# First column pair reworked: A12 product added straight from PSUM, row tiles rehomed over five buffers, part saves moved between queues, split order changed

A Trainium2 kernel in raw Bass, reviewed for correctness before it was run.

## The reference

~~~python
import math
import jax, jax.numpy as jnp
from jax import lax
import numpy as np
D_MODEL = 2048
BATCH = 1
SEQ = 1024
DEPTH = 1
CHUNK = 64
D_MIX = D_MODEL
EPS = 1e-6
A_WIDTH = D_MIX // 4
A_GROUPS = 4
A_GDIM = A_WIDTH // A_GROUPS
A_BLOCK = 128
B_HEAD_DIM = 64
B_HEADS = (D_MIX // 2) // B_HEAD_DIM
B_KV_HEADS = 4
B_GQA = B_HEADS // B_KV_HEADS
B_WIDTH = B_HEADS * B_HEAD_DIM
B_KV_WIDTH = B_KV_HEADS * B_HEAD_DIM
WINDOW = 128
WIN_CHUNKS = WINDOW // CHUNK
BAND = WIN_CHUNKS * CHUNK
C_WIDTH = D_MIX - A_WIDTH - B_WIDTH
POOL_SIZES = (2, 4, 8, 16)
C_GROUPS = 4
C_GDIM = C_WIDTH // C_GROUPS
REL_BUCKETS = 32
REL_MAX_DIST = 128
IN_SIZES = (A_WIDTH, A_WIDTH, A_WIDTH,
            B_WIDTH, B_KV_WIDTH, B_KV_WIDTH, B_WIDTH,
            C_WIDTH, C_WIDTH)
D_IN = A_WIDTH * 3 + B_WIDTH * 2 + B_KV_WIDTH * 2 + C_WIDTH * 2
kernel_name = "hybrid_gmlp_swa_pool_streaming_encoder"
def _split_points():
    pts, acc = [], 0
    for s in IN_SIZES[:-1]:
        acc += s
        pts.append(acc)
    return pts
def _rmsnorm(x, g):
    x32 = x.astype(jnp.float32)
    y = x32 * lax.rsqrt(jnp.mean(x32 * x32, axis=-1, keepdims=True) + EPS)
    return (y * g.astype(jnp.float32)).astype(x.dtype)
def _layernorm(x, g, b):
    x32 = x.astype(jnp.float32)
    mu = jnp.mean(x32, axis=-1, keepdims=True)
    var = jnp.mean(jnp.square(x32 - mu), axis=-1, keepdims=True)
    y = (x32 - mu) * lax.rsqrt(var + EPS)
    return (y * g.astype(jnp.float32) + b.astype(jnp.float32)).astype(x.dtype)
def _t5_buckets(rel):
    nb = REL_BUCKETS // 2
    ret = (rel > 0).astype(np.int32) * nb
    n = np.abs(rel)
    max_exact = nb // 2
    large = max_exact + (np.log(np.maximum(n, 1).astype(np.float32) / max_exact)
                         / np.float32(math.log(REL_MAX_DIST / max_exact))
                         * (nb - max_exact)).astype(np.int32)
    large = np.minimum(large, nb - 1)
    return (ret + np.where(n < max_exact, n, large)).astype(np.int32)
def _spatial_gating(u, v, ln_g, ln_b, w_s, b_s):
    B, S, _ = u.shape
    u = jax.nn.gelu(u, approximate=False)
    v = _layernorm(jax.nn.gelu(v, approximate=False), ln_g, ln_b)
    v = v.reshape(B, S // A_BLOCK, A_BLOCK, A_GROUPS, A_GDIM)
    pos = np.arange(A_BLOCK) // CHUNK
    mask = jnp.asarray(pos[None, :] <= pos[:, None], dtype=w_s.dtype)
    mixed = jnp.einsum('gij,bnjgd->bnigd', w_s * mask[None], v)
    mixed = mixed + jnp.transpose(b_s)[None, None, :, :, None]
    return u * mixed.reshape(B, S, A_WIDTH)
def _band(t, n_chunks):
    B, S, H, D = t.shape
    pad = (WIN_CHUNKS - 1) * CHUNK
    tp = jnp.pad(t, ((0, 0), (pad, 0), (0, 0), (0, 0)))
    tp = tp.reshape(B, n_chunks + WIN_CHUNKS - 1, CHUNK, H, D)
    return jnp.concatenate([tp[:, i:i + n_chunks] for i in range(WIN_CHUNKS)], axis=2)
def _swa_sink_attention(q, k, v, sinks, rel_bias):
    B, S, _ = q.shape
    nC = S // CHUNK
    qb = q.reshape(B, nC, CHUNK, B_KV_HEADS, B_GQA, B_HEAD_DIM)
    kb = _band(k.reshape(B, S, B_KV_HEADS, B_HEAD_DIM), nC)
    vb = _band(v.reshape(B, S, B_KV_HEADS, B_HEAD_DIM), nC)
    logits = jnp.einsum('bcqkgd,bcjkd->bckgqj', qb, kb).astype(jnp.float32)
    logits = logits * (1.0 / math.sqrt(B_HEAD_DIM))
    qi = np.arange(CHUNK)[:, None]
    kj = np.arange(BAND)[None, :]
    buckets = _t5_buckets(kj - (WIN_CHUNKS - 1) * CHUNK - qi)
    bias = jnp.transpose(rel_bias.astype(jnp.float32)[buckets], (2, 0, 1))
    logits = logits + bias.reshape(B_KV_HEADS, B_GQA, CHUNK, BAND)[None, None]
    key_chunk = jnp.arange(nC)[:, None] - (WIN_CHUNKS - 1) + (jnp.arange(BAND) // CHUNK)[None, :]
    valid = (key_chunk >= 0)[None, :, None, None, None, :]
    logits = jnp.where(valid, logits, jnp.float32(-1e30))
    sink = sinks.astype(jnp.float32).reshape(B_KV_HEADS, B_GQA)[None, None, :, :, None, None]
    m = jnp.maximum(jnp.max(logits, axis=-1, keepdims=True), sink)
    p = jnp.exp(logits - m)
    p = p / (jnp.sum(p, axis=-1, keepdims=True) + jnp.exp(sink - m))
    out = jnp.einsum('bckgqj,bcjkd->bcqkgd', p.astype(v.dtype), vb)
    return out.reshape(B, S, B_WIDTH)
def _multiscale_pool(xc, w_pool, scale):
    B, S, _ = xc.shape
    xg = xc.reshape(B, S, C_GROUPS, C_GDIM).astype(jnp.float32)
    cs = jnp.pad(lax.cumsum(xg, axis=1), ((0, 0), (1, 0), (0, 0), (0, 0)))
    t = jnp.arange(1, S + 1, dtype=jnp.float32)
    outs = []
    for g, w in enumerate(POOL_SIZES):
        c = cs[:, :, g]
        upper = c[:, 1:]
        lower = jnp.pad(c, ((0, 0), (w - 1, 0), (0, 0)))[:, :S]
        cnt = jnp.minimum(t, jnp.float32(w))[None, :, None]
        outs.append((upper - lower) / cnt - xg[:, :, g])
    pooled = jnp.stack(outs, axis=2).astype(xc.dtype)
    y = jnp.einsum('bsgd,gde->bsge', pooled, w_pool).reshape(B, S, C_WIDTH)
    return y * scale
def setup_inputs(seed: int = 0) -> dict:
    key = jax.random.key(seed)
    ks = jax.random.split(key, 13)
    f32 = jnp.float32
    n = lambda k, shape: jax.random.normal(k, shape, dtype=f32)
    return {
        "x": n(ks[0], (BATCH, SEQ, D_MODEL)),
        "norm_g": 1.0 + 0.1 * n(ks[1], (DEPTH, D_MODEL)),
        "w_in": n(ks[2], (DEPTH, D_MODEL, D_IN)) * D_MODEL ** -0.5,
        "a_ln_g": 1.0 + 0.1 * n(ks[3], (DEPTH, A_WIDTH)),
        "a_ln_b": 0.1 * n(ks[4], (DEPTH, A_WIDTH)),
        "a_w_s": n(ks[5], (DEPTH, A_GROUPS, A_BLOCK, A_BLOCK)) * A_BLOCK ** -0.5,
        "a_b_s": 1.0 + 0.1 * n(ks[6], (DEPTH, A_GROUPS, A_BLOCK)),
        "b_sinks": n(ks[7], (DEPTH, B_HEADS)),
        "rel_bias": 0.5 * n(ks[8], (REL_BUCKETS, B_HEADS)),
        "c_w_pool": n(ks[9], (DEPTH, C_GROUPS, C_GDIM, C_GDIM)) * C_GDIM ** -0.5,
        "c_scale": 1.0 + 0.1 * n(ks[10], (DEPTH, C_WIDTH)),
        "w_out": n(ks[11], (DEPTH, D_MIX, D_MODEL)) * D_MIX ** -0.5,
        "final_g": 1.0 + 0.1 * n(ks[12], (D_MODEL,)),
    }
def reference(x, norm_g, w_in, a_ln_g, a_ln_b, a_w_s, a_b_s, b_sinks, rel_bias,
              c_w_pool, c_scale, w_out, final_g):
    pts = _split_points()
    for l in range(DEPTH):
        h = _rmsnorm(x, norm_g[l])
        proj = jnp.einsum('bsd,de->bse', h, w_in[l])
        ua, va, ga, q, k, v, gb, xc, gc = jnp.split(proj, pts, axis=-1)
        ya = _spatial_gating(ua, va, a_ln_g[l], a_ln_b[l], a_w_s[l], a_b_s[l])
        yb = _swa_sink_attention(q, k, v, b_sinks[l], rel_bias)
        yc = _multiscale_pool(xc, c_w_pool[l], c_scale[l])
        mix = jnp.concatenate([ya * jax.nn.silu(ga),
                               yb * jax.nn.silu(gb),
                               yc * jax.nn.silu(gc)], axis=-1)
        x = x + jnp.einsum('bse,ed->bsd', mix, w_out[l])
    return _rmsnorm(x, final_g)
_drawn_inputs = setup_inputs
def setup_inputs(seed=0):
    import zlib
    import numpy as np
    out = dict(_drawn_inputs(seed))
    spreads = {}
    factors = {'a_ln_g': 3.791,
     'a_ln_b': 3.707,
     'a_b_s': 2.991,
     'b_sinks': 33.159,
     'rel_bias': 3.246,
     'c_scale': 2.752}
    for name, (base, spread) in spreads.items():
        noise = np.random.default_rng([zlib.crc32(name.encode()), seed]).standard_normal(out[name].shape)
        drawn = base * np.exp(spread * noise) if base else spread * noise
        out[name] = __import__('jax').numpy.asarray(drawn.astype(out[name].dtype))
    for name, factor in factors.items():
        out[name] = (out[name] * factor).astype(out[name].dtype)
    return out
~~~

## The kernel before

This version passed the check below.

Parts that the change does not touch are left out, as marked.

~~~python
import math
from contextlib import ExitStack
import numpy as np
import concourse.bass as bass
from concourse import mybir
ALU = mybir.AluOpType
ACT = mybir.ActivationFunctionType
AX = mybir.AxisListType
F32 = mybir.dt.float32
F32R = mybir.dt.float32r
P = 128
SEQ, D = 1024, 2048
HALVES = 2
HS = SEQ // HALVES
ST = HS // P
KT = D // P
CHUNK = 64
HEADS, KV_HEADS, DH = 16, 4, 64
EPS = 1e-6
REL_BUCKETS, REL_MAX_DIST = 32, 128
COLS = 256
REL = 192
WINDOW = 3 * CHUNK
POOLS = (2, 4, 8, 16)
HIST = 16
GW = 2048
PAIRS = 7
PAIR_F, PAIR_TA, PAIR_TB, PAIR_C, PAIR_A, PAIR_O = range(6)
PRODUCTS = 7
STEPS = 2 * PRODUCTS
CHUNKS = PAIRS * STEPS
TOTAL = CHUNKS
Q_A12, Q_A11, Q_S2, Q_S1, Q_S4, Q_S3, Q_A22 = range(PRODUCTS)
B11, B12, B21, B22 = range(4)
KB = KT // 2
WARM_UP = 16
S_SLOTS = 8
EARLY = (Q_A12, Q_A11, Q_S2, Q_S1, Q_S4, Q_S3, Q_A22)
LATE = (Q_A11, Q_S2, Q_S3, Q_S1, Q_S4, Q_A12, Q_A22)
FIRST = (Q_A11, Q_A12, Q_S3, Q_S2, Q_S1, Q_S4, Q_A22)
ORDERS = (FIRST, EARLY, LATE, LATE, EARLY, EARLY, EARLY)
def step(p, g):
    return STEPS * p + g
def early(p):
    return ORDERS[p] is not LATE
FIRST_BLOCKS = ((B11, B21, B12),) + tuple((B21, B11, B12) if early(p) else (B11, B12, B22) for p in range(1, PAIRS))
BUFS = [(0, 1, 2)]
# ... lines 48 to 50 left out
ROLE_LOADS = ((2, 2, 2),) + tuple((3, 1, 2) if early(p) else (1, 1, 2) for p in range(1, PAIRS))
ROLE = ((0, 1, 1, 1, 2, 0, 1),) + tuple((0, 1, 1, 2, 0, 2, 1) if early(p) else (0, 0, 1, 1, 2, 2, 0)
                                        for p in range(1, PAIRS))
RAW_LOAD = ((1, 1, 0, 0, 0, 2, 0),) + tuple((1, 1, 0, 0, 2, 0, 0) if early(p) else (1, 0, 0, 0, 1, 2, 0)
                                            for p in range(1, PAIRS))
SUMS = tuple({4: 3, 5: 4, 6: 1, 7: 2, 10: 5, 11: 6, 12: 7, 13: 8} if early(p) else
             {2: 2, 3: 4, 4: 1, 5: 3, 6: 5, 7: 6, 12: 7, 13: 8} for p in range(PAIRS))
SUMS = ({4: 1, 5: 2, 6: 3, 7: 4, 8: 5, 9: 6, 12: 7, 13: 8},) + SUMS[1:]
def loaded(p, role, k):
    n = k
    for before in range(p):
        for r in range(3):
            if BUFS[before][r] == BUFS[p][role]:
                n += ROLE_LOADS[before][r]
    return 16 * (n - (1 if BUFS[p][role] == BUFS[0][0] else 0))
ADDS = ({Q_A11: 0, Q_A12: 0, Q_S3: 0, Q_S2: 1, Q_S1: 2, Q_S4: 1, Q_A22: 1},) + tuple(
    {Q_A12: 1 if p >= PAIR_O or not early(p) else 0, Q_A11: 1 if early(p) else 0, Q_S2: 1, Q_S1: 2,
     Q_S4: 1, Q_S3: 2 if early(p) else 1, Q_A22: 1} for p in range(1, PAIRS))
def added(p, q, st):
    n = sum(ST * sum(ADDS[b].values()) for b in range(p))
    for k in ORDERS[p]:
        if k == q:
            return n + ADDS[p][q] * (st + 1)
        n += ST * ADDS[p][k]
def first_copies(p, st):
    return ST * sum(1 for b in range(p) if early(b) and b < PAIR_O) + st + 1
def p1_copies(p, st):
    return ST * sum(1 if early(b) else 2 for b in range(p)) + (1 if early(p) else 2) * (st + 1)
def u_copies(p, st):
    return ST * sum(1 for b in range(p) if early(b)) + st + 1
PIECES = 32
PIECE_AT = tuple(step(PAIR_TA, 8) + m for m in range(16)) + tuple(step(PAIR_TB, 11) + m for m in range(16))
PIECE_OF = {t: m for m, t in enumerate(PIECE_AT)}
def piece(m):
    return m // 16, m // 8 % 2, 4 * (m // 16) + m % 8 // 2, m % 2
POOL_AT = step(PAIR_A, 0)
POOL_UNITS = ((0, 0), (0, 1), (1, 0), (1, 1), (0, 2), (0, 3), (1, 2), (1, 3))
SCALE_A22 = {4: (0, 1, 2, 3), 5: (4, 5, 6, 7)}
SUM_S3 = {3: (0, 1, 2, 3), 4: (4, 5, 6, 7)}
SUM_S2 = {5: (0, 1, 2, 3), 6: (4, 5, 6, 7)}
SUM_S1 = {7: (0, 1, 2, 3), 8: (4, 5, 6, 7)}
SUM_S4 = {9: (0, 1, 2, 3), 10: (4, 5, 6, 7)}
ROW_TILES = HALVES * ST
ROWS_LOADED = {5: 0, 6: 1, 7: 2, 8: 3, 9: 4, 11: 5, 13: 6, 15: 7}
AT_ROOT = (10, 17)
AT_ROWS = (12, 19)
AT_KV = (13, 18)
AT_TURN = (14, 19)
AT_TABLE = 15
AT_GELU = (13, 18)
AT_STATS = (14, 19)
AT_NORM = ((15, 16), (19, 20))
AT_SGU = ((17, 18), (20, 21))
SAVED_EARLY = 4
K_1 = (0, 2, 4, 6, 12, 14, 8, 10)
K_2 = (1, 3, 5, 7, 13, 15, 9, 11)
def s2(n):
    return STEPS + n
M_ORDER = (0, 1, 2, 3, 4, 5, 6, 7, 12, 13, 14, 15, 9, 11, 8, 10)
JOBS = (
# ... lines 111 to 118 left out
STAGES = 6
ITEMS = {"m": 1, "s": 3, "t": 2}
# ... lines 121 to 135 left out
STORED = stage_table()
# ... lines 137 to 149 left out
def build(nc, x, x_t, w_b, norm_g, ln_g, ln_b, w_s, b_s, sinks, rel_bias, one_hot, inv_count, w_pool,
          c_scale, final_g, out):
    table = nc.dram_tensor("rel_table", [CHUNK, HEADS, REL], F32).ap()
    x_parts = nc.dram_tensor("x_parts", [PRODUCTS, KB, P, 2, HS], F32).ap()
    m_parts = nc.dram_tensor("m_parts", [PRODUCTS, KB, P, 2, HS], F32).ap()
    k_second = nc.dram_tensor("k_second", [2, P, SEQ], F32).ap()
    v_second = nc.dram_tensor("v_second", [P, HALVES * ST, P], F32).ap()
    mixed_dram = nc.dram_tensor("mixed_dram", [HALVES, P, ST, 512], F32).ap()
    with ExitStack() as ctx:
        base = (nc.sbuf_base + 31) // 32 * 32
        arena_floats = 55360
        arena = ctx.enter_context(nc.sbuf_tensor("arena", [P, arena_floats], F32))
# ... lines 162 to 169 left out
        def sb(name, shape, dt=F32):
            return ctx.enter_context(nc.sbuf_tensor(name, shape, dt))
        def psum(name):
            return ctx.enter_context(nc.psum_tensor(name, [P, 512], F32))
        def sem(name):
            return ctx.enter_context(nc.semaphore(name))
# ... lines 176 to 231 left out
                   "a21": [quad("xc0", at_ln), quad("xc1", at_k + 8 * kb)],
                   "a22": [quad(f"xd{h}", at_k + 4 * h * kb) for h in range(2)]}
        a11, a12, a21, a22 = ([x_quads[name][r // 4][:, r % 4, :] for r in range(KB)]
                              for name in ("a11", "a12", "a21", "a22"))
        row_homes = (at_stage, at_ln, at_k + 8 * kb, at_x1, at_x1 + 4 * kb)
        row_buffers = [place(f"rows{i}", [P, D], offset=home) for i, home in enumerate(row_homes)]
        row_tile = [row_buffers[max(t - ST + 1, 0)] for t in range(ROW_TILES)]
        kv = (y11[PAIR_F], y21[PAIR_F])
        va = (y12[PAIR_F], y22[PAIR_F])
        stage_c = place("stage_c", [P, 4, HS], F32R, offset=at_b[3])
        stages = (stage[:, 0:2, :], stage[:, 2:4, :], stage_b[:, 0:2, :], stage_b[:, 2:4, :],
                  stage_c[:, 0:2, :], stage_c[:, 2:4, :])
        q_tiles = ((y11[PAIR_TA], y21[PAIR_TA]), (y12[PAIR_TB], y22[PAIR_TB]))
# ... lines 245 to 290 left out
        GATES = ((step(PAIR_TA, 10), y12[PAIR_TA], rstd_row[0], ACT.Silu), (step(PAIR_TA, 12), y22[PAIR_TA], rstd_row[1], ACT.Silu),
# ... lines 292 to 295 left out
        GATE_FROM = ((PAIR_TA, Q_S4), (PAIR_TA, Q_S3), (PAIR_TB, Q_A12), (PAIR_TB, Q_A22), (PAIR_C, Q_A12), (PAIR_C, Q_A22),
# ... lines 297 to 316 left out
        T = [psum(f"t_bank{i}") for i in range(2)]
        N = [psum(f"n_bank{i}") for i in range(4)]
        e_banks = ctx.enter_context(nc.psum_tensor("e_bank", [P, 2, 512], F32))
        E = [e_banks[:, i, :] for i in range(2)]
        PT_bank, O_bank = T[0], T[1]
        SGU_BANKS = ((E[0], E[1], E[0], E[1]), (T[0], T[1], E[0], E[1]))
# ... lines 323 to 351 left out
        mixed_saved, mixed_loaded = sem("mixed_saved"), [sem(f"mixed_loaded{h}") for h in range(HALVES)]
        sums_made, s_hi_done, s_lo_done = sem("sums_made"), sem("s_hi_done"), sem("s_lo_done")
        stored = [sem(f"stored{i}") for i in range(STAGES)]
        s_loaded = [sem(f"s_loaded{i}") for i in range(S_SLOTS)]
        s_free = sem("s_free")
        w_loaded = [[sem(f"w_loaded{b}{c}") for c in range(2)] for b in range(3)]
        w_summed, y11_summed, y21_summed = sem("w_summed"), sem("y11_summed"), sem("y21_summed")
        first_copied, p1_copied, u_copied = sem("first_copied"), sem("p1_copied"), sem("u_copied")
        y_added = sem("y_added")
        y_scaled_t, y_gated = sem("y_scaled_t"), sem("y_gated")
        pool_in, pool_ready, c_done, a_done = sem("pool_in"), sem("pool_ready"), sem("c_done"), sem("a_done")
        first_res_loaded, res_loaded, res_added = sem("first_res_loaded"), sem("res_loaded"), sem("res_added")
        final_g_loaded = sem("final_g_loaded")
# ... lines 365 to 371 left out
        def wait_weights(eng, J, part):
# ... lines 373 to 376 left out
            if j in SUMS[p]:
                eng.wait_ge(w_summed, 8 * p + SUMS[p][j])
            else:
                role = ROLE[p][j // 2]
# ... lines 381 to 392 left out
        def _(sp):
            def load_first(n, part):
                sp.dma_start(Wb[BUFS[0][0]][n][:, 512 * part:512 * part + 512],
                             w_b[0, FIRST_BLOCKS[0][0], n, :, 512 * part:512 * part + 512]
                             ).then_inc(first_loaded[4 * n + part], 16)
            def load_a11(r):
                sp.dma_start(a11[r][:], x_t[0, r]).then_inc(a11_loaded[r], 16)
            def load_quad(name, h, done):
# ... lines 401 to 403 left out
            def save_early(n):
                for k in range(4):
                    q, i, hi, lo = first_slot(n, k)
                    sp.wait_ge(f_lo_done, first_index(n, k))
                    sp.dma_start(x_parts[q, i].rearrange("p h s -> p (h s)"),
                                 s_ring[:, i, :, :].bitcast(F32).rearrange("p h s -> p (h s)")).then_inc(f_saved[i], 16)
            def load_rows(t):
                if t == 0:
                    sp.wait_ge(f_lo_done, 20)
                elif t < ST:
                    sp.wait_ge(rows_squared, t)
                elif t < ST + 2:
                    sp.wait_ge(f_lo_done, 40)
                else:
                    sp.wait_ge(s4_made, KB)
                sp.dma_start(row_tile[t][:], x[P * t:P * t + P, :]).then_inc(rows_loaded[max(t - ST + 1, 0)], 16)
            def rows(a, n):
                return bass.AP(a.tensor, 0, [[0, P], [1, n]])
            def load_constants():
                for dst, src in ((rel_sb[:], rel_bias), (one_hot_sb[:], one_hot), (sink_sb[:], rows(sinks, HEADS)),
                                 (inv_sb[:].rearrange("p g i -> p (g i)"), rows(inv_count, 4 * HIST)),
                                 (w_pool_sb[:].rearrange("p g i -> p (g i)"), w_pool), (c_scale_sb[:], c_scale)):
                    sp.dma_start(dst, src).then_inc(consts_loaded, 16)
            def load_layer_constants():
                sp.wait_ge(rows_squared, 5)
                for dst, src in ((ln_g_sb[:], rows(ln_g, 512)), (ln_b_sb[:], rows(ln_b, 512)),
                                 (w_s_sb[:].rearrange("p g i -> p (g i)"), w_s),
                                 (b_s_sb[:].rearrange("p g i -> p (g i)"), rows(b_s, 512))):
                    sp.dma_start(dst, src).then_inc(ln_loaded, 16)
            def save_table():
                sp.wait_ge(table_copied, 1)
# ... lines 435 to 585 left out
            def result_loads(n):
# ... lines 587 to 598 left out
                if n == STEPS * PAIR_A + 13:
                    sp.wait_ge(a_done, 1)
                    sp.dma_start(y11[PAIR_O][:], x_rows(0, 0)).then_inc(first_res_loaded, 16)
                if n == STEPS * PAIR_O + 2:
                    sp.wait_ge(a_done, 2)
                    sp.dma_start(final_g_sb[:], rows(final_g, D)).then_inc(final_g_loaded, 16)
                if n == STEPS * PAIR_O + 8:
                    sp.dma_start(y11[PAIR_O + 1][:], x_rows(0, 2)).then_inc(first_res_loaded, 16)
                if p >= PAIR_O:
                    i = 3 * (p - PAIR_O)
# ... lines 609 to 611 left out
                                sp.wait_ge(res_added, i + k)
                            sp.dma_start(residual[:], x_rows(m, 2 * (p - PAIR_O) + c)).then_inc(res_loaded, 16)
            sp.dma_start(norm_g_sb[:], norm_g).then_inc(norm_g_loaded, 16)
            load_a11(0)
            load_first(0, 0)
            for r in range(1, KB):
                load_first(r // 4, r % 4)
                load_a11(r)
            second, third = BUFS[0][1:]
            load_w(second, 0, FIRST_BLOCKS[0][1], 0)
            load_quad("a12", 0, a12_loaded)
            save_early(0)
            load_w(second, 0, FIRST_BLOCKS[0][1], 1)
            load_quad("a12", 1, a12_loaded)
            for n in range(CHUNKS):
                J = n
                save_jobs(J)
                if n < SAVED_EARLY - 1:
                    save_early(n + 1)
                if n < 2:
                    load_w(third, 0, FIRST_BLOCKS[0][2], n)
                    load_quad("a21", n, a21_loaded)
                if n in (2, 3):
                    load_quad("a22", n - 2, a22_loaded)
                pair_loads(n)
                if n in ROWS_LOADED:
                    load_rows(ROWS_LOADED[n])
                if n == 6:
                    load_constants()
                if n == AT_TABLE + 2:
                    save_table()
                if n == 10:
                    load_layer_constants()
                if n == 18:
                    sp.wait_ge(table_stored, 16)
                    sp.wait_ge(rows_squared, 6)
                    load_bias(0)
                for half in range(HALVES):
# ... lines 650 to 676 left out
        def _(pool):
# ... lines 678 to 682 left out
            def save_first(n):
                for k in range(4):
                    q, i, hi, lo = first_slot(n, k)
                    pool.wait_ge(f_lo_done, first_index(n, k))
                    pool.dma_start(x_parts[q, i].rearrange("p h s -> p (h s)"),
                                   s_ring[:, i, :, :].bitcast(F32).rearrange("p h s -> p (h s)")).then_inc(f_saved_late[i], 16)
            pool.memset(ones[:], 1.0).then_inc(consts_set, 1)
            pool.memset(eps_sb[:], EPS).then_inc(consts_set, 1)
# ... lines 691 to 704 left out
        def _(sc):
# ... lines 706 to 737 left out
            def second_scale(y, st, count):
                sc.wait_ge(y_inverted, count)
                sc.wait_ge(y_weighed, 4)
                sc.activation(y[:, st, :], y[:, st, :], ACT.Copy, scale=rstd_y[1][:, st:st + 1]).then_inc(y_scaled, 1)
            def split_hi(J, parts=(0, 1)):
                for part in parts:
                    wait_weights(sc, J, part)
# ... lines 745 to 748 left out
                    sc.activation(w_hi[:, J % 2, part], w_source(J)[:, part], ACT.Copy).then_inc(hi_done, 1)
            def first_hi(n, k):
                q, i, hi, lo = first_slot(n, k)
                src, scale = first_source(q, i)
# ... lines 753 to 760 left out
                elif q == Q_S4:
                    sc.wait_ge(s4_made, i + 1)
                elif q == Q_S3:
                    sc.wait_ge(s3_made, i + 1)
                else:
                    sc.wait_ge(a22_scaled, i + 1)
                if n >= 2:
# ... lines 768 to 773 left out
                    else:
                        sc.wait_ge(f_saved_late[i], 16 * ((n - SAVED_EARLY) // 2))
                if scale is None:
                    sc.activation(hi, src[:], ACT.Copy).then_inc(f_hi_done, 1)
                else:
                    sc.activation(hi, src[:], ACT.Copy, scale=scale).then_inc(f_hi_done, 1)
            def scale_a22(r):
                sc.wait_ge(a22_loaded[r // 4], 16)
                sc.activation(a22[r][:], a22[r][:], ACT.Copy, scale=gain(Q_A22, r)).then_inc(a22_scaled, 1)
            def square_rows(t):
                sc.wait_ge(rows_loaded[max(t - ST + 1, 0)], 16 * (t + 1) if t < ST else 16)
                sc.activation(row_tile[t][:], row_tile[t][:], ACT.Square, accum_out=ssq_x[:, t:t + 1]
                              ).then_inc(rows_squared, 1)
            def row_roots(half):
                sc.wait_ge(consts_set, 3)
                sc.wait_ge(rows_squared, ST * (half + 1))
                sc.activation(root_row[:, half, :], ssq_x[:, ST * half:ST * half + ST], ACT.Sqrt, bias=eps_sb[:],
                              scale=1.0 / D).then_inc(root_done, 1)
            def copy_rows(half):
                sc.wait_ge(rows_made, half + 1)
                sc.activation(rstd_row[half][:], E[1], ACT.Copy).then_inc(rows_copied, 1)
            def keys_values(half):
                sc.wait_ge(rstd_done, half + 1)
                sc.wait_ge(f_lo_done, 4 * STEPS)
                sc.wait_ge(rows_squared, ST + 2)
                if half == 1:
                    sc.wait_ge(v2_saved, 16)
                for st in range(ST):
                    if half == 0:
                        sc.wait_ge(y11_summed, st + 1)
                    else:
                        sc.wait_ge(y_added, added(PAIR_F, Q_A22, st))
                    scale, y = rstd_col[:, half, st:st + 1], kv[half][:, st, :]
                    sc.activation(y[:, 0:2 * P], y[:, 0:2 * P], ACT.Copy, scale=scale).then_inc(k_scaled, 1)
                    sc.activation(v[:, ST * half + st, :], y[:, 2 * P:3 * P], ACT.Copy, scale=scale).then_inc(v_evac, 1)
                    sc.activation(v2[:, st, :], y[:, 3 * P:4 * P], ACT.Copy, scale=scale).then_inc(v_evac, 1)
# ... lines 810 to 815 left out
            def va_out(half):
                sc.wait_ge(rstd_done, half + 1)
                for st in range(ST):
                    sc.wait_ge(y_added, added(PAIR_F, (Q_S4, Q_S1)[half], st))
                    sc.activation(va[half][:, st, :], va[half][:, st, :], ACT.Gelu, scale=rstd_col[:, half, st:st + 1]
                                  ).then_inc(va_evac, 1)
# ... lines 822 to 867 left out
            def copy_first(p, sts):
# ... lines 869 to 872 left out
                for st in sts:
                    wait_chain(sc, bank_done, group_done, PRODUCTS * p + ORDERS[p].index(Q_A12), st)
                    sc.activation(y11[p][:, st, :], N[st][:], ACT.Copy).then_inc(first_copied, 1)
            def copy_p1(p, sts):
                if p == PAIR_TB:
# ... lines 878 to 884 left out
                for st in sts:
                    wait_chain(sc, bank_done, group_done, PRODUCTS * p + ORDERS[p].index(Q_A11), st)
                    sc.activation(y12[p][:, st, :], N[st][:], ACT.Copy).then_inc(p1_copied, 1)
                    if not early(p):
                        sc.activation(y11[p][:, st, :], N[st][:], ACT.Copy).then_inc(p1_copied, 1)
            def copy_s3(sts):
                for st in sts:
                    wait_chain(sc, bank_done, group_done, ORDERS[PAIR_F].index(Q_S3), st)
                    sc.activation(y21[PAIR_F][:, st, :], N[st][:], ACT.Copy).then_inc(u_copied, 1)
            def copy_u(p, sts):
                if p == PAIR_TA:
                    sc.wait_ge(rows_squared, ROW_TILES)
                elif p == PAIR_A:
                    sc.wait_ge(o_evac, PIECES)
# ... lines 899 to 902 left out
                for st in sts:
                    sc.wait_ge(y_added, added(p, Q_S2, st))
                    sc.activation(y21[p][:, st, :], y12[p][:, st, :], ACT.Copy).then_inc(u_copied, 1)
            def copies_of(J, before):
                pp, jj = divmod(J - 1 if before else J, STEPS)
                sts = (ST - 1,) if before else range(ST - 1)
                if jj % 2 == 1:
                    q = ORDERS[pp][jj // 2]
                    if q == Q_A12 and early(pp) and pp < PAIR_O:
                        copy_first(pp, sts)
                    if q == Q_A11:
                        copy_p1(pp, sts)
                    if q == Q_S3 and pp == PAIR_F:
                        copy_s3(sts)
                    if q == Q_S2 and early(pp) and pp > PAIR_F and before:
# ... lines 918 to 921 left out
            def query_hi(m):
                blk, half, i, tp = piece(m)
                p, q = q_from[blk][half]
                sc.wait_ge(y_added, added(p, q, i % 4))
                if m == 0:
                    sc.wait_ge(v2_saved, 32)
# ... lines 928 to 951 left out
            for J in range(TOTAL):
                p, j = divmod(J, STEPS)
                if 0 < J < 2 * STEPS:
                    copies_of(J, True)
                if J == 0:
                    for k in range(4):
                        split_hi(1, (k,))
                        first_hi(1, k)
                elif J + 1 < TOTAL and J not in SUM_S3:
                    split_hi(J + 1)
                if 0 < J < STEPS - 1:
                    for k in range(4):
                        first_hi(J + 1, k)
                if J in SUM_S3:
                    split_hi(J + 1)
                for r in SCALE_A22.get(J, ()):
                    scale_a22(r)
                if J - 1 in ROWS_LOADED:
                    square_rows(ROWS_LOADED[J - 1])
                if J == AT_TABLE + 1:
                    sc.wait_ge(table_made, 1)
                    sc.activation(table_sb[:], E[0][0:HEADS, 0:REL], ACT.Copy).then_inc(table_copied, 1)
                for half in range(HALVES):
                    if J == AT_ROOT[half]:
                        row_roots(half)
# ... lines 977 to 998 left out
                for n, (t, tile, rstd, fn) in enumerate(GATES):
                    if J == t:
                        gate(n + 1, tile, fn)
                for t, kind, i, pairs in JOBS:
                    if t == J:
                        job(kind, i)
                if j == 2 * EARLY.index(Q_S2) + 1 and early(p) and p > PAIR_F:
                    copy_u(p, range(ST - 1))
                if J == step(PAIR_O + 1, 12):
                    finish_first()
            last_square(0)
            last_square(1)
            second_root(0, 2, 2)
# ... lines 1012 to 1023 left out
        def _(ve):
            settled = [0]
            def settle(ins):
                settled[0] += 1
                ins.then_inc(dve_settled, 1)
                ve.wait_ge(dve_settled, settled[0])
            def split_lo(J, parts=(0, 1)):
                for part in parts:
                    ve.wait_ge(hi_done, split_index(J, part) + 1)
                    width = GW // split_parts(J)
                    part = slice(width * part, width * part + width)
                    ve.tensor_tensor(w_lo[:, J % 2, part], w_source(J)[:, part], w_hi[:, J % 2, part].bitcast(F32),
                                     ALU.subtract).then_inc(lo_done, 1)
            def first_lo(n, k):
                q, i, hi, lo = first_slot(n, k)
                src, scale = first_source(q, i)
# ... lines 1040 to 1048 left out
            def sum_s2(r):
                ve.wait_ge(a22_scaled, r + 1)
                ve.scalar_tensor_tensor(out=a11[r][:], in0=a11[r][:], scalar=minus_g_sb[:, r:r + 1], in1=a22[r][:],
                                        op0=ALU.mult, op1=ALU.add).then_inc(s2_made, 1)
            def sum_s1(r):
                ve.scalar_tensor_tensor(out=a21[r][:], in0=a21[r][:], scalar=norm_g_sb[:, r:r + 1], in1=a22[r][:],
                                        op0=ALU.mult, op1=ALU.add).then_inc(s1_made, 1)
            def sum_s4(r):
                ve.scalar_tensor_tensor(out=a12[r][:], in0=a12[r][:], scalar=gain(Q_S4, r), in1=a11[r][:],
# ... lines 1058 to 1128 left out
            def weight_sum(p, count, c, out, a, b, op, *loads):
                for role, k in loads:
                    ve.wait_ge(w_loaded[BUFS[p][role]][c], loaded(p, role, k))
                out, a, b = (Wb[BUFS[p][role]][c] for role in (out, a, b))
                ve.tensor_tensor(out[:], a[:], b[:], op).then_inc(w_summed, 1)
                ve.wait_ge(w_summed, 8 * p + count)
            def weight_sums(n):
                p, j = divmod(n, STEPS)
# ... lines 1137 to 1156 left out
                else:
# ... lines 1158 to 1162 left out
                    if j in (10, 11):
                        weight_sum(p, j - 3, j - 10, 0, 2, 0, ALU.subtract, (2, 2))
            def add(out, st, to):
                ve.tensor_tensor(out[:, st, :], N[st][:], to[:, st, :], ALU.add).then_inc(y_added, 1)
            def first_of_y21(p):
                if p == PAIR_TB:
                    ve.wait_ge(k_turned, 4)
                else:
                    wait_stored(ve, "t", 1)
            def first_of_y22(p):
                if p == PAIR_F:
                    ve.wait_ge(rows_squared, ST)
                elif p == PAIR_TA:
                    ve.wait_ge(rows_squared, ROW_TILES)
                elif p == PAIR_TB:
                    ve.wait_ge(mixed_done, 2 * ST)
                elif p == PAIR_C:
                    wait_stored(ve, "t", 1)
# ... lines 1181 to 1186 left out
            def add_chain(p, q, sts):
# ... lines 1188 to 1190 left out
                for st in sts:
                    if q == Q_A11:
                        ve.wait_ge(p1_copied, p1_copies(p, st))
                        if p < PAIR_O:
                            ve.wait_ge(first_copied, first_copies(p, st))
                        else:
                            ve.wait_ge(y_added, added(p, Q_A12, st))
                        ve.tensor_tensor(y11[p][:, st, :], y11[p][:, st, :], y12[p][:, st, :], ALU.add
                                         ).then_inc(y_added, 1)
                        continue
                    wait_chain(ve, bank_done, group_done, n, st)
                    if q == Q_A12:
                        if early(p):
                            ve.wait_ge(first_res_loaded, 16 * (p - PAIR_O + 1))
                        else:
                            ve.wait_ge(p1_copied, p1_copies(p, st))
                        add(y11[p], st, y11[p])
                    elif q == Q_S2:
                        ve.wait_ge(p1_copied, p1_copies(p, st))
                        add(y12[p], st, y12[p])
                    elif q == Q_S1:
                        first_of_y22(p)
                        if p == PAIR_F:
                            ve.wait_ge(y21_summed, st + 1)
                            add(y22[p], st, y21[p])
                        elif early(p):
                            ve.wait_ge(y_added, added(p, Q_S2, st))
                            ve.wait_ge(u_copied, u_copies(p, st))
                            add(y22[p], st, y12[p])
                        else:
                            ve.wait_ge(y_added, added(p, Q_S3, st))
                            add(y22[p], st, y21[p])
                        add(y12[p], st, y12[p])
                    elif q == Q_S4:
                        ve.wait_ge(y_added, added(p, Q_S1, st))
                        add(y12[p], st, y12[p])
                    elif q == Q_S3:
                        if early(p):
                            ve.wait_ge(y_added, added(p, Q_S1, st))
                            ve.wait_ge(u_copied, u_copies(p, st))
                            add(y22[p], st, y22[p])
                            add(y21[p], st, y21[p])
                        else:
                            first_of_y21(p)
                            ve.wait_ge(y_added, added(p, Q_S2, st))
                            add(y21[p], st, y12[p])
                    else:
                        ve.wait_ge(y_added, added(p, Q_S1 if p == PAIR_F else Q_S3, st))
                        add(y21[p], st, y21[p])
            def sum_y11(st):
                ve.wait_ge(first_copied, first_copies(PAIR_F, st))
                ve.wait_ge(p1_copied, p1_copies(PAIR_F, st))
                ve.tensor_tensor(y11[PAIR_F][:, st, :], y11[PAIR_F][:, st, :], y12[PAIR_F][:, st, :], ALU.add
                                 ).then_inc(y11_summed, 1)
            def sum_y21(st):
                ve.wait_ge(u_copied, u_copies(PAIR_F, st))
                ve.wait_ge(y_added, added(PAIR_F, Q_S2, st))
                ve.tensor_tensor(y21[PAIR_F][:, st, :], y21[PAIR_F][:, st, :], y12[PAIR_F][:, st, :], ALU.add
                                 ).then_inc(y21_summed, 1)
            def add_residual(p, k):
                i = 3 * (p - PAIR_O) + k
                ve.wait_ge(res_loaded, 16 * (i + 1))
                if k == 0:
                    ve.wait_ge(u_copied, u_copies(p, ST - 1))
                    ve.wait_ge(y_added, added(p, Q_S1, ST - 1))
                elif k == 1:
                    ve.wait_ge(y_added, added(p, Q_S3, ST - 2))
                elif p < PAIRS - 1:
                    ve.wait_ge(y_added, added(p, Q_A22, ST - 2))
                else:
                    ve.wait_ge(y_added, added(p, Q_S3, ST - 1))
                y = (y12, y22, y21)[k][p]
                ve.tensor_tensor(y[:], y[:], residual[:], ALU.add).then_inc(res_added, 1)
                ve.wait_ge(res_added, i + 1)
            def weigh(i):
# ... lines 1266 to 1271 left out
            def scale_rows(n):
                tile, rstd = GATES[n][1:3]
                ve.wait_ge(rows_copied, HALVES)
                ve.wait_ge(y_added, added(*GATE_FROM[n], ST - 1))
                ve.tensor_tensor(tile[:], tile[:], rstd[:].unsqueeze(1).broadcast_to([P, 4, HS]), ALU.mult
                                 ).then_inc(y_scaled_t, 1)
            def pool_half(u):
                half, j = POOL_UNITS[u]
                if u == 0:
                    ve.wait_ge(o_evac, 24)
                    ve.wait_ge(s_ready, PIECES)
                ve.wait_ge(y_added, added(PAIR_C, (Q_S4, Q_S1)[half], ST - 1))
                settle(ve.tensor_copy(pool_x[:, 0:HIST], hist[:, j, :]))
                settle(ve.tensor_tensor(pool_x[:, HIST:HIST + HS], pool_src[half][:, j, :], rstd_row[half][:], ALU.mult))
# ... lines 1286 to 1352 left out
            def finish_first():
                ve.wait_ge(ssq_done, 6 * ST)
                ve.tensor_reduce(ssq_sum[0][:], ssq[0][:], AX.X, ALU.add).then_inc(ssq_summed, 1)
                ve.wait_ge(y_root, 1)
                ve.reciprocal(rstd_y[0][:], root_y[0][:]).then_inc(y_inverted, 1)
# ... lines 1358 to 1363 left out
            def second_root(st, n, count):
                ve.wait_ge(ssq_done, 7 * ST + st + n)
                ve.tensor_reduce(ssq_sum[1][:, st:st + n], ssq[1][:, st:st + n, :], AX.X, ALU.add).then_inc(ssq_summed, 1)
                ve.wait_ge(y_root, count)
                ve.reciprocal(rstd_y[1][:, st:st + n], root_y[1][:, st:st + n]).then_inc(y_inverted, 1)
# ... lines 1369 to 1380 left out
            for n in range(CHUNKS):
                J = n
                p, j = divmod(n, STEPS)
                if n > 0 and j % 2 == 0:
                    was_p, was = divmod(n // 2 - 1, PRODUCTS)
                    add_chain(was_p, ORDERS[was_p][was], (ST - 1,))
                if n == 0:
                    for k in range(4):
                        split_lo(1, (k,))
                        first_lo(1, k)
                if 0 < n < STEPS - 1:
                    for r in SUM_S3.get(n, ()):
                        sum_s3(r)
                    weight_sums(n)
                    for r in SUM_S2.get(n, ()):
                        sum_s2(r)
                    for r in SUM_S1.get(n, ()):
                        sum_s1(r)
                    for r in SUM_S4.get(n, ()):
                        sum_s4(r)
                    if n in SUM_S3:
                        first_lo(n + 1, 0)
                        first_lo(n + 1, 1)
                        split_lo(J + 1)
                        first_lo(n + 1, 2)
                        first_lo(n + 1, 3)
                    else:
                        split_lo(J + 1)
                        for k in range(4):
                            first_lo(n + 1, k)
                if n == 6:
                    for st in range(ST):
                        sum_y11(st)
                if n == 8:
                    for st in range(ST):
                        sum_y21(st)
                if J - 1 in PIECE_OF:
                    softmax_scores(PIECE_OF[J - 1])
                if STEPS <= J + 1 < TOTAL:
# ... lines 1420 to 1501 left out
        def _(pe):
# ... lines 1503 to 1527 left out
                    mm.then_inc(k_turned, 1)
            def bank_free(n, st):
                if n == 0:
                    return
                p, at = divmod(n // 2 - 1, PRODUCTS)
                q = ORDERS[p][at]
                if q == Q_A12 and early(p) and p < PAIR_O:
                    pe.wait_ge(first_copied, first_copies(p, st))
                elif q == Q_A11:
                    pe.wait_ge(p1_copied, p1_copies(p, st))
                elif q == Q_S3 and p == PAIR_F:
                    pe.wait_ge(u_copied, u_copies(p, st))
                else:
                    pe.wait_ge(y_added, added(p, q, st))
            def operand_ready(n, k):
                b = 4 * n + k
# ... lines 1544 to 1564 left out
            def pair_step(n):
                J = n
# ... lines 1567 to 1731 left out
def kernel(x, norm_g, w_in, a_ln_g, a_ln_b, a_w_s, a_b_s, b_sinks, rel_bias, c_w_pool, c_scale, w_out, final_g):
# ... lines 1733 to 1758 left out
    args = [nc.dram_tensor(k, a.shape, mybir.dt.from_np(a.dtype), kind="ExternalInput").ap()
            for k, a in arrays.items()]
    out = nc.dram_tensor("out_dram", (SEQ, D), F32, kind="ExternalOutput").ap()
# ... lines 1762 to 1765 left out
~~~

## The change

The change shortens the first column pair. The A12 product is no longer copied out by ScalarE and summed later; VectorE adds its PSUM bank to the saved A11 product in one instruction counted by `y_added`. Row tiles for the RMS statistics use the five buffers in a new pattern (`ROW_HOME`), with later root and broadcast steps and squares moved to the end of the ScalarE step. Only two steps of operand parts are saved by the SP queue; the rest go through the Pool queue, and the A22 loads wait for the first of those saves. Early loads and hi/lo splits are interleaved so that each matmul operand arrives sooner.

~~~diff
--- before.py
+++ after.py
@@ -62,9 +62,9 @@
         for r in range(3):
             if BUFS[before][r] == BUFS[p][role]:
                 n += ROLE_LOADS[before][r]
     return 16 * (n - (1 if BUFS[p][role] == BUFS[0][0] else 0))
-ADDS = ({Q_A11: 0, Q_A12: 0, Q_S3: 0, Q_S2: 1, Q_S1: 2, Q_S4: 1, Q_A22: 1},) + tuple(
+ADDS = ({Q_A11: 0, Q_A12: 1, Q_S3: 0, Q_S2: 1, Q_S1: 2, Q_S4: 1, Q_A22: 1},) + tuple(
     {Q_A12: 1 if p >= PAIR_O or not early(p) else 0, Q_A11: 1 if early(p) else 0, Q_S2: 1, Q_S1: 2,
      Q_S4: 1, Q_S3: 2 if early(p) else 1, Q_A22: 1} for p in range(1, PAIRS))
 def added(p, q, st):
     n = sum(ST * sum(ADDS[b].values()) for b in range(p))
@@ -72,9 +72,9 @@
         if k == q:
             return n + ADDS[p][q] * (st + 1)
         n += ST * ADDS[p][k]
 def first_copies(p, st):
-    return ST * sum(1 for b in range(p) if early(b) and b < PAIR_O) + st + 1
+    return ST * sum(1 for b in range(PAIR_TA, p) if early(b) and b < PAIR_O) + st + 1
 def p1_copies(p, st):
     return ST * sum(1 if early(b) else 2 for b in range(p)) + (1 if early(p) else 2) * (st + 1)
 def u_copies(p, st):
     return ST * sum(1 for b in range(p) if early(b)) + st + 1
@@ -90,19 +90,22 @@
 SUM_S2 = {5: (0, 1, 2, 3), 6: (4, 5, 6, 7)}
 SUM_S1 = {7: (0, 1, 2, 3), 8: (4, 5, 6, 7)}
 SUM_S4 = {9: (0, 1, 2, 3), 10: (4, 5, 6, 7)}
 ROW_TILES = HALVES * ST
-ROWS_LOADED = {5: 0, 6: 1, 7: 2, 8: 3, 9: 4, 11: 5, 13: 6, 15: 7}
-AT_ROOT = (10, 17)
-AT_ROWS = (12, 19)
+ROWS_LOADED = {5: 0, 6: 1, 7: 2, 9: 3, 10: 4, 11: 5, 13: 6, 15: 7}
+AT_ROOT = (11, 17)
+AT_ROWS = (13, 19)
 AT_KV = (13, 18)
 AT_TURN = (14, 19)
 AT_TABLE = 15
 AT_GELU = (13, 18)
 AT_STATS = (14, 19)
 AT_NORM = ((15, 16), (19, 20))
 AT_SGU = ((17, 18), (20, 21))
-SAVED_EARLY = 4
+SAVED_EARLY = 2
+ROW_HOME = (0, 0, 0, 1, 2, 3, 4, 3)
+def row_loads(t):
+    return sum(1 for i in ROW_HOME[:t + 1] if i == ROW_HOME[t])
 K_1 = (0, 2, 4, 6, 12, 14, 8, 10)
 K_2 = (1, 3, 5, 7, 13, 15, 9, 11)
 def s2(n):
     return STEPS + n
@@ -234,9 +237,9 @@
         a11, a12, a21, a22 = ([x_quads[name][r // 4][:, r % 4, :] for r in range(KB)]
                               for name in ("a11", "a12", "a21", "a22"))
         row_homes = (at_stage, at_ln, at_k + 8 * kb, at_x1, at_x1 + 4 * kb)
         row_buffers = [place(f"rows{i}", [P, D], offset=home) for i, home in enumerate(row_homes)]
-        row_tile = [row_buffers[max(t - ST + 1, 0)] for t in range(ROW_TILES)]
+        row_tile = [row_buffers[i] for i in ROW_HOME]
         kv = (y11[PAIR_F], y21[PAIR_F])
         va = (y12[PAIR_F], y22[PAIR_F])
         stage_c = place("stage_c", [P, 4, HS], F32R, offset=at_b[3])
         stages = (stage[:, 0:2, :], stage[:, 2:4, :], stage_b[:, 0:2, :], stage_b[:, 2:4, :],
@@ -354,9 +357,9 @@
         stored = [sem(f"stored{i}") for i in range(STAGES)]
         s_loaded = [sem(f"s_loaded{i}") for i in range(S_SLOTS)]
         s_free = sem("s_free")
         w_loaded = [[sem(f"w_loaded{b}{c}") for c in range(2)] for b in range(3)]
-        w_summed, y11_summed, y21_summed = sem("w_summed"), sem("y11_summed"), sem("y21_summed")
+        w_summed, y21_summed = sem("w_summed"), sem("y21_summed")
         first_copied, p1_copied, u_copied = sem("first_copied"), sem("p1_copied"), sem("u_copied")
         y_added = sem("y_added")
         y_scaled_t, y_gated = sem("y_scaled_t"), sem("y_gated")
         pool_in, pool_ready, c_done, a_done = sem("pool_in"), sem("pool_ready"), sem("c_done"), sem("a_done")
@@ -406,27 +409,32 @@
                     q, i, hi, lo = first_slot(n, k)
                     sp.wait_ge(f_lo_done, first_index(n, k))
                     sp.dma_start(x_parts[q, i].rearrange("p h s -> p (h s)"),
                                  s_ring[:, i, :, :].bitcast(F32).rearrange("p h s -> p (h s)")).then_inc(f_saved[i], 16)
+            def saves_done(n):
+                for k in range(4):
+                    sp.wait_ge(f_saved_late[first_slot(n, k)[1]], 16 * ((n - SAVED_EARLY) // 2 + 1))
             def load_rows(t):
                 if t == 0:
                     sp.wait_ge(f_lo_done, 20)
-                elif t < ST:
+                elif t < 3:
                     sp.wait_ge(rows_squared, t)
-                elif t < ST + 2:
+                elif t < 5:
                     sp.wait_ge(f_lo_done, 40)
-                else:
+                elif t < 7:
                     sp.wait_ge(s4_made, KB)
-                sp.dma_start(row_tile[t][:], x[P * t:P * t + P, :]).then_inc(rows_loaded[max(t - ST + 1, 0)], 16)
+                else:
+                    sp.wait_ge(rows_squared, 6)
+                sp.dma_start(row_tile[t][:], x[P * t:P * t + P, :]).then_inc(rows_loaded[ROW_HOME[t]], 16)
             def rows(a, n):
                 return bass.AP(a.tensor, 0, [[0, P], [1, n]])
             def load_constants():
                 for dst, src in ((rel_sb[:], rel_bias), (one_hot_sb[:], one_hot), (sink_sb[:], rows(sinks, HEADS)),
                                  (inv_sb[:].rearrange("p g i -> p (g i)"), rows(inv_count, 4 * HIST)),
                                  (w_pool_sb[:].rearrange("p g i -> p (g i)"), w_pool), (c_scale_sb[:], c_scale)):
                     sp.dma_start(dst, src).then_inc(consts_loaded, 16)
             def load_layer_constants():
-                sp.wait_ge(rows_squared, 5)
+                sp.wait_ge(rows_squared, 4)
                 for dst, src in ((ln_g_sb[:], rows(ln_g, 512)), (ln_b_sb[:], rows(ln_b, 512)),
                                  (w_s_sb[:].rearrange("p g i -> p (g i)"), w_s),
                                  (b_s_sb[:].rearrange("p g i -> p (g i)"), rows(b_s, 512))):
                     sp.dma_start(dst, src).then_inc(ln_loaded, 16)
@@ -614,10 +622,10 @@
             sp.dma_start(norm_g_sb[:], norm_g).then_inc(norm_g_loaded, 16)
             load_a11(0)
             load_first(0, 0)
             for r in range(1, KB):
+                load_a11(r)
                 load_first(r // 4, r % 4)
-                load_a11(r)
             second, third = BUFS[0][1:]
             load_w(second, 0, FIRST_BLOCKS[0][1], 0)
             load_quad("a12", 0, a12_loaded)
             save_early(0)
@@ -627,8 +635,10 @@
                 J = n
                 save_jobs(J)
                 if n < SAVED_EARLY - 1:
                     save_early(n + 1)
+                if n in (2, 3):
+                    saves_done(n)
                 if n < 2:
                     load_w(third, 0, FIRST_BLOCKS[0][2], n)
                     load_quad("a21", n, a21_loaded)
                 if n in (2, 3):
@@ -639,9 +649,9 @@
                 if n == 6:
                     load_constants()
                 if n == AT_TABLE + 2:
                     save_table()
-                if n == 10:
+                if n == 11:
                     load_layer_constants()
                 if n == 18:
                     sp.wait_ge(table_stored, 16)
                     sp.wait_ge(rows_squared, 6)
@@ -780,9 +790,9 @@
             def scale_a22(r):
                 sc.wait_ge(a22_loaded[r // 4], 16)
                 sc.activation(a22[r][:], a22[r][:], ACT.Copy, scale=gain(Q_A22, r)).then_inc(a22_scaled, 1)
             def square_rows(t):
-                sc.wait_ge(rows_loaded[max(t - ST + 1, 0)], 16 * (t + 1) if t < ST else 16)
+                sc.wait_ge(rows_loaded[ROW_HOME[t]], 16 * row_loads(t))
                 sc.activation(row_tile[t][:], row_tile[t][:], ACT.Square, accum_out=ssq_x[:, t:t + 1]
                               ).then_inc(rows_squared, 1)
             def row_roots(half):
                 sc.wait_ge(consts_set, 3)
@@ -794,14 +804,14 @@
                 sc.activation(rstd_row[half][:], E[1], ACT.Copy).then_inc(rows_copied, 1)
             def keys_values(half):
                 sc.wait_ge(rstd_done, half + 1)
                 sc.wait_ge(f_lo_done, 4 * STEPS)
-                sc.wait_ge(rows_squared, ST + 2)
+                sc.wait_ge(rows_squared, 5)
                 if half == 1:
                     sc.wait_ge(v2_saved, 16)
                 for st in range(ST):
                     if half == 0:
-                        sc.wait_ge(y11_summed, st + 1)
+                        sc.wait_ge(y_added, added(PAIR_F, Q_A12, st))
                     else:
                         sc.wait_ge(y_added, added(PAIR_F, Q_A22, st))
                     scale, y = rstd_col[:, half, st:st + 1], kv[half][:, st, :]
                     sc.activation(y[:, 0:2 * P], y[:, 0:2 * P], ACT.Copy, scale=scale).then_inc(k_scaled, 1)
@@ -907,9 +917,9 @@
                 pp, jj = divmod(J - 1 if before else J, STEPS)
                 sts = (ST - 1,) if before else range(ST - 1)
                 if jj % 2 == 1:
                     q = ORDERS[pp][jj // 2]
-                    if q == Q_A12 and early(pp) and pp < PAIR_O:
+                    if q == Q_A12 and early(pp) and PAIR_F < pp < PAIR_O:
                         copy_first(pp, sts)
                     if q == Q_A11:
                         copy_p1(pp, sts)
                     if q == Q_S3 and pp == PAIR_F:
@@ -954,21 +964,20 @@
                 if 0 < J < 2 * STEPS:
                     copies_of(J, True)
                 if J == 0:
                     for k in range(4):
+                        first_hi(1, k)
                         split_hi(1, (k,))
-                        first_hi(1, k)
                 elif J + 1 < TOTAL and J not in SUM_S3:
                     split_hi(J + 1)
                 if 0 < J < STEPS - 1:
-                    for k in range(4):
+                    first_hi(J + 1, 0)
+                    if J in SUM_S3:
+                        split_hi(J + 1)
+                    for k in range(1, 4):
                         first_hi(J + 1, k)
-                if J in SUM_S3:
-                    split_hi(J + 1)
                 for r in SCALE_A22.get(J, ()):
                     scale_a22(r)
-                if J - 1 in ROWS_LOADED:
-                    square_rows(ROWS_LOADED[J - 1])
                 if J == AT_TABLE + 1:
                     sc.wait_ge(table_made, 1)
                     sc.activation(table_sb[:], E[0][0:HEADS, 0:REL], ACT.Copy).then_inc(table_copied, 1)
                 for half in range(HALVES):
@@ -1001,8 +1010,10 @@
                         gate(n + 1, tile, fn)
                 for t, kind, i, pairs in JOBS:
                     if t == J:
                         job(kind, i)
+                if J - 1 in ROWS_LOADED:
+                    square_rows(ROWS_LOADED[J - 1])
                 if j == 2 * EARLY.index(Q_S2) + 1 and early(p) and p > PAIR_F:
                     copy_u(p, range(ST - 1))
                 if J == step(PAIR_O + 1, 12):
                     finish_first()
@@ -1170,9 +1181,9 @@
                 else:
                     wait_stored(ve, "t", 1)
             def first_of_y22(p):
                 if p == PAIR_F:
-                    ve.wait_ge(rows_squared, ST)
+                    ve.wait_ge(rows_squared, 3)
                 elif p == PAIR_TA:
                     ve.wait_ge(rows_squared, ROW_TILES)
                 elif p == PAIR_TB:
                     ve.wait_ge(mixed_done, 2 * ST)
@@ -1198,9 +1209,12 @@
                         ve.tensor_tensor(y11[p][:, st, :], y11[p][:, st, :], y12[p][:, st, :], ALU.add
                                          ).then_inc(y_added, 1)
                         continue
                     wait_chain(ve, bank_done, group_done, n, st)
-                    if q == Q_A12:
+                    if q == Q_A12 and p == PAIR_F:
+                        ve.wait_ge(p1_copied, p1_copies(p, st))
+                        add(y11[p], st, y12[p])
+                    elif q == Q_A12:
                         if early(p):
                             ve.wait_ge(first_res_loaded, 16 * (p - PAIR_O + 1))
                         else:
                             ve.wait_ge(p1_copied, p1_copies(p, st))
@@ -1236,13 +1250,8 @@
                             add(y21[p], st, y12[p])
                     else:
                         ve.wait_ge(y_added, added(p, Q_S1 if p == PAIR_F else Q_S3, st))
                         add(y21[p], st, y21[p])
-            def sum_y11(st):
-                ve.wait_ge(first_copied, first_copies(PAIR_F, st))
-                ve.wait_ge(p1_copied, p1_copies(PAIR_F, st))
-                ve.tensor_tensor(y11[PAIR_F][:, st, :], y11[PAIR_F][:, st, :], y12[PAIR_F][:, st, :], ALU.add
-                                 ).then_inc(y11_summed, 1)
             def sum_y21(st):
                 ve.wait_ge(u_copied, u_copies(PAIR_F, st))
                 ve.wait_ge(y_added, added(PAIR_F, Q_S2, st))
                 ve.tensor_tensor(y21[PAIR_F][:, st, :], y21[PAIR_F][:, st, :], y12[PAIR_F][:, st, :], ALU.add
@@ -1385,10 +1394,10 @@
                     was_p, was = divmod(n // 2 - 1, PRODUCTS)
                     add_chain(was_p, ORDERS[was_p][was], (ST - 1,))
                 if n == 0:
                     for k in range(4):
+                        first_lo(1, k)
                         split_lo(1, (k,))
-                        first_lo(1, k)
                 if 0 < n < STEPS - 1:
                     for r in SUM_S3.get(n, ()):
                         sum_s3(r)
                     weight_sums(n)
@@ -1399,19 +1408,17 @@
                     for r in SUM_S4.get(n, ()):
                         sum_s4(r)
                     if n in SUM_S3:
                         first_lo(n + 1, 0)
+                        split_lo(J + 1, (0,))
                         first_lo(n + 1, 1)
-                        split_lo(J + 1)
+                        split_lo(J + 1, (1,))
                         first_lo(n + 1, 2)
                         first_lo(n + 1, 3)
                     else:
                         split_lo(J + 1)
                         for k in range(4):
                             first_lo(n + 1, k)
-                if n == 6:
-                    for st in range(ST):
-                        sum_y11(st)
                 if n == 8:
                     for st in range(ST):
                         sum_y21(st)
                 if J - 1 in PIECE_OF:
@@ -1530,9 +1537,9 @@
                 if n == 0:
                     return
                 p, at = divmod(n // 2 - 1, PRODUCTS)
                 q = ORDERS[p][at]
-                if q == Q_A12 and early(p) and p < PAIR_O:
+                if q == Q_A12 and early(p) and PAIR_F < p < PAIR_O:
                     pe.wait_ge(first_copied, first_copies(p, st))
                 elif q == Q_A11:
                     pe.wait_ge(p1_copied, p1_copies(p, st))
                 elif q == Q_S3 and p == PAIR_F:
~~~

## The check

The check is the build for the chip, then a run in the instruction-level simulator with its race detector on. The run must end, and the outputs must be finite and agree with the reference within bounds. The ways it can end:

A. it passes
B. a data race: two accesses to the same memory (SBUF, PSUM or DRAM) that nothing orders, a PSUM bank conflict among them
C. a semaphore race: a wait that different increments can meet, or an increment or clear that is not ordered with a wait and can change what the wait sees
D. deadlock or hang: instructions wait on each other for ever, whether the build finds the cycle, the simulator stops, or the run times out
E. NaN or inf turns up in an output or on the way
F. wrong values: finite, but they differ from the reference by more than the check allows
G. a read of memory that was never written or still holds another tile's data, or an access out of bounds
H. the build refuses the kernel: no space, an operand or instruction that the hardware rules do not allow, or a check of the builder such as low-precision accumulation
I. the chip stops the program with an error

## The review, before the run

**A12 add, PSUM banks.** In pair F, `add(y11[p], st, y12[p])` reads `N[st]` after `wait_chain` and reads y12 after `ve.wait_ge(p1_copied, p1_copies(p, st))`, which is st+1. ScalarE makes those copies at J=1 and at the start of J=2.
- `bank_free` now excludes F from the `first_copied` branch. PE therefore waits `y_added >= added(F, Q_A12, st)` = st+1 before reusing the bank.
- The later Q_S2 update of y12 is on VectorE, behind a `wait_chain` for PE matmuls issued after that `y_added` wait, so it follows this read.

**Counts.** With `Q_A12: 1`, the `y_added` totals for F run A12 1–4, S2 5–8, S1 9–16, S4 17–20, A22 21–24.
- Every visible wait goes through `added`, so all of them shift together.
- `keys_values(0)` waits for 1–4 in place of the removed `y11_summed`.
- `first_copies` starts at PAIR_TA, and `copies_of` skips F, so TA expects 1–4 and gets 1–4.
- `add_chain` must still return for Q_A11 and Q_S3 and must not return for Q_A12. That test is in lines left out. A test on `ADDS` fits; a list of names would stall PE at n=4.

**Row buffers.** The homes are 0,0,0,1,2,3,4,3.
- Tiles 1 and 2 wait for `rows_squared` 1 and 2.
- Tiles 3 and 4 take the at_ln and at_k+8kb homes under `f_lo_done` 40, as old tiles 4 and 5 did.
- Tiles 5 and 6 take the at_x1 homes under `s4_made` 8.
- Tile 7 reuses buffer 3 under `rows_squared` 6, which includes tile 5.
- `row_loads` gives 1,2,3,1,1,1,1,2, matching the increments of 16 on each semaphore.

**Who reuses these homes.**
- y22[F] needs buffer 0: 3 squares.
- The layer constants need buffer 1: 4 squares.
- `keys_values` needs buffer 2: 5 squares.
- `load_bias` keeps 6, which covers more than before.
- y21/y22 of TA wait for `ROW_TILES`.
- Only an unseen wait for exactly 7 squares would be wrong now, because buffer 3 is busy until the eighth. None is visible.

**Order of squares.** Tiles are squared at J=6,7,8,10,11,12,14,16.
- `row_roots(0)` at 11 needs 4, reached at 10. `row_roots(1)` at 17 needs 8, reached at 16. `keys_values(0)` at 13 needs 5, reached at 11. ScalarE has no self-deadlock here.
- SP at n=11 waits for `s4_made` 8, which VectorE makes at n=10. The old SP wait at n=10 already implied that, since the square at J=10 followed `first_hi(11, k)`.
- SP at n=15 waits for the square at J=12.
- `AT_ROOT`/`AT_ROWS` of 11/13 keep the spacing and parity of the second half (17/19), so the odd-step adds create no new kind of cycle.

**Saves.** Slot i serves steps n and n-2.
- For n=2,3 the predecessor is an SP save (steps 0 and 1, saved before the loop and at n=0).
- For n=4 the wait is `16 * ((4 - 2) // 2)` = 16, exactly the first Pool save of that slot. n=6 gives 32, and so on.
- `saves_done(2)` and `saves_done(3)` also wait for 16. The Trainium skill's DMA page says only the full 16 means the data has landed.
- The next Pool save of a slot cannot start before ScalarE has seen that 16, so two DMAs never share the count.
- SP at n=2 depends on VectorE at n=1, whose A12 and weight inputs SP issued before the loop. A21 loads are issued at n=0,1. No cycle.

**Split order.** hi/lo splits and first parts use separate semaphores, each still incremented in the same order. `first_hi(4, 0)` needs `s3_made` 1. `split_hi(4)` needs `w_summed` 1, made by VectorE before its first lo. At J=0 both engines and the loads swap alike.

**Numerics.** y11 is the same sum with one fewer SBUF round trip. Shapes and dtypes are unchanged.

**Least trust.** Left-out users of `SAVED_EARLY`, such as the Pool loop's range and the later `x_parts` reloads. Each slot now has one SP save and six Pool saves, against two and five. A literal count there would hang or race. The constant is named and used in formulas wherever it is visible.

Chances: A 76, B 7, C 2, D 9, E 1, F 2, G 2, H 1, I 0.

Forecast: A.

## The result

The version passed the check. It also gave the right result on a Trainium2 chip.

## Which parts matter

Each of these was run through the same check:

- the change without its part at lines 428 to 784 (from `sp.wait_ge(rows_squared, 5)`) of the kernel before: deadlocked ("DeadlockException: Deadlock detected! / simulate(): machine quiescent with 15 timeline(s) still parked — deadlock: /   core 0 I-1381: parked on SemWait { wait: SyncWait { sync_type: semaphore, id: 132, ant_name: Some("f_lo_done"), wait_mode: sem_ge_imm, wait_value: Some(49), wait_reg: None }, receive_overhead_ns: 8 }")

## Why

**The run with a part left out.** The part covers lines 428 to 784 of the earlier kernel. Without it, five things revert:
- the layer-constant wait goes back to 5 squares;
- the A11 and first-weight load order goes back;
- the `saves_done` calls disappear;
- the layer constants move back to `n == 10`;
- `square_rows` goes back to the wait `16 * (t + 1) if t < ST else 16` on `rows_loaded[max(t - ST + 1, 0)]`.

The new `ROW_HOME`, `ROWS_LOADED` and `load_rows` stay.

In that mix, SP's `load_rows(3)` at n=9 increments `rows_loaded[1]`. ScalarE's `square_rows(3)`, last in step J=10, waits for `rows_loaded[0]` to reach 64. Only tiles 0, 1 and 2 feed that semaphore, so it stops at 48. ScalarE waits for an increment that SP never issues to that semaphore.

The message agrees. By J=10 ScalarE has issued `first_hi(11, k)`, so `f_lo_done` can reach 4 × 12 = 48. The 49th comes from step 12, whose high part belongs to J=11. A waiter for 49 is therefore parked. SP also stalls at n=10: its fifth square would be tile 4, at J=11. Whether that stall alone would hang was not run, because the part bundles several edits.

**Row tiles in the full change.** The wait `16 * row_loads(t)` on `rows_loaded[ROW_HOME[t]]` asks for 16, 32, 48, 16, 16, 16, 16, 32. That is 16 for each load into the tile's buffer up to and including that tile.

Loads that share a buffer are kept apart by squares. Tiles 1 and 2 wait for `rows_squared` 1 and 2. Tile 7 waits for 6, which includes tile 5 in the same buffer. Two loads are never in flight on one of these semaphores.

The changed thresholds of later users of the homes fit the last tile in each buffer; which home each user takes is set in lines left out. Buffer 0 ends with tile 2, hence 3. Buffer 1 holds tile 3, hence `sp.wait_ge(rows_squared, 4)`. Buffer 2 holds tile 4, hence 5 in `keys_values`. `row_roots(0)` needs 4 squares at J=11, and the fourth is made at J=10.

**A12 straight from PSUM.** `add(y11[p], st, y12[p])` waits for the product through `wait_chain` and for y12 through `p1_copied`. PE reuses the bank only after `y_added` reaches `added(p, q, st)`.

`Q_A12: 1` adds 4 to every later threshold, as the instruction adds 4 increments. With the 0 kept and the add still issued, those waits would be met four increments too early; what the left-out test in `add_chain` would do with a 0 is not shown.

**The dropped copies.** ScalarE skips `copy_first` in pair F, `bank_free` excludes F, and `first_copies` counts from `PAIR_TA`. With `range(p)` kept, TA would ask for 5 to 8 where its own copies give 1 to 4. None of these slips was run.

**Part saves.** Steps 0 and 1 are saved by SP, later ones by Pool. For step 4 ScalarE waits for `16 * ((4 - 2) // 2)` = 16, the first Pool save of that slot. The next save of a slot needs `f_lo_done`, which follows that wait, so two saves never share a count.

**Not settled.** The bodies of `load_quad` and the Pool loop are left out. Whether `saves_done` is needed for correctness or only delays the A22 loads is open. The swapped load and split orders were not run alone.

## On a chip

The version also gave the right result on a Trainium2 chip, but that shows only the timings which occurred there. The Trainium skill's DMA page says queue order does not order one DMA's writes against another's and that only the full count of 16 shows landed data; the visible waits on row loads and part saves ask for full counts, by the code.

## The review in hindsight

The forecast of A was right. The step that carried most was "`row_loads` gives 1,2,3,1,1,1,1,2, matching the increments of 16 on each semaphore." The run with the part left out fits this being a sensitive place, though it reverted other edits too: with the old formula the fourth square asks for 64 where three loads give 48.

The review also tied each changed `rows_squared` threshold to the last tile in its buffer, counted `y_added` through pair F, and checked that TA's `first_copies` starts again at 1. The counts follow from the printed lines; which home each later user takes is set in lines left out.

Its least trusted place was the left-out users of `SAVED_EARLY`. That was a fair doubt, and the passing run closes it as far as the check goes. The review did not ask whether `saves_done` is required or only paces the loads; no run shown answers that. No flaw in the reasoning that changes the outcome appears.

## What to carry to other kernels

When tiles are mapped to buffers anew, change the loader's semaphore, the consumer's wait and the count of earlier loads from one table, and compare each wait with the increments that semaphore can ever receive. Here the new mapping with the old wait formula, in a run that reverted four other edits as well, hung, with 48 available against 64 asked. Then recount every other wait on the shared counter of finished tiles, since each one may stand for the last tile in some buffer or for a number of finished results.
